# A change to a kernel

A Trainium2 kernel in Tile. Each change is traced through the code before it is run; then its result is given, and at the end why.

## The inputs

From the reference program:

~~~python
D_MODEL = 1024
BATCH = 1
SEQ = 512
DEPTH = 2
M_HEADS = 4
M_HEAD_DIM = 128
M_WIDTH = M_HEADS * M_HEAD_DIM
M_CONV = 4
M_CHUNK = 128
M_INIT = -1e30
ROPE_DIM = 64
ROPE_THETA = 10000.0
S_HEADS = 8
S_HEAD_DIM = ROPE_DIM
S_WIDTH = S_HEADS * S_HEAD_DIM
S_KV_RANK = 256
IDX_HEADS = 4
IDX_DIM = ROPE_DIM
IDX_TOPK_MAX = 256
S_QBLOCK = 64
DA_HEADS = 4
DA_HEAD_DIM = ROPE_DIM
DA_V_DIM = 2 * DA_HEAD_DIM
DA_WIDTH = DA_HEADS * DA_V_DIM
DA_QBLOCK = 128
N_BRANCH = 3
BRANCH_WIDTH = 512
FF_DIM = ((8 * D_MODEL + 3 * 256 - 1) // (3 * 256)) * 256
EPS = 1e-6
_SEG_SIZES = (
    2 * M_WIDTH,
    M_WIDTH,
    M_WIDTH,
    2 * M_HEADS,
    S_WIDTH,
    S_KV_RANK,
    IDX_HEADS * IDX_DIM,
    IDX_DIM,
    IDX_HEADS,
    2 * DA_HEADS * DA_HEAD_DIM,
    2 * DA_HEADS * DA_HEAD_DIM,
    DA_WIDTH,
    N_BRANCH * D_MODEL,
)
IN_COLS = sum(_SEG_SIZES)
EXPAND = 2
D_INNER = EXPAND * D_MODEL
NEG = -1e30
A_WIDTH = D_INNER // 2
POOL_SIZES = (2, 4, 8, 16)
B_GROUPS = 4
def setup_inputs(seed=0):
    out = dict(first_inputs(seed))
    for name, value in second_inputs(seed + 1).items():
        if name != "x":
            out[name + "_2"] = value
    return out
def setup_inputs(seed=0):
    import zlib
    import numpy as np
    out = dict(_drawn_inputs(seed))
    spreads = {}
    factors = {'b_gate': 6.873,
     'mlstm_conv_b': 3.14,
     'mlstm_norm_g': 5.177,
     'dsa_kv_norm_g': 8.0,
     'dsa_q_norm_g': 8.0,
     'dsa_k_norm_g': 8.0,
     'diff_q_norm_g': 4.37,
     'diff_k_norm_g': 4.245,
     'diff_lambda': 4.205,
     'diff_out_norm_g': 3.55,
     'even_norm_2': 7.877,
     'even_pool_scale_2': 8.0,
     'even_bs_2': 8.0,
     'odd_norm_2': 8.0}
    for name, (base, spread) in spreads.items():
        noise = np.random.default_rng([zlib.crc32(name.encode()), seed]).standard_normal(out[name].shape)
        drawn = base * np.exp(spread * noise) if base else spread * noise
        out[name] = __import__('jax').numpy.asarray(drawn.astype(out[name].dtype))
    for name, factor in factors.items():
        out[name] = (out[name] * factor).astype(out[name].dtype)
    return out
~~~

## The kernel

This version passes the check below. Parts that the changes do not touch are left out, as marked.

~~~python
import math
from contextlib import ExitStack
import concourse.bass as bass
import concourse.tile as tile
from concourse import mybir
from concourse._compat import with_exitstack
from concourse.masks import make_identity
FT = mybir.dt.float32
FR = mybir.dt.float32r
AF = mybir.ActivationFunctionType
OP = mybir.AluOpType
AX = mybir.AxisListType
P = 128
D = 1024
T = 512
NT = T // P
KD = D // P
# ... lines 18 to 21 left out
C_MQK, C_MV, C_MO, C_IF, C_SQ, C_CKV, C_IK, C_DQ, C_DK, C_DV, C_G = (
    0, 1024, 1536, 2048, 2056, 2568, 3080, 3148, 3660, 4172, 4684)
SLOTS = 8
NDIL = 3
DILS = (1, 4, 16)
POOLS = (2, 4, 8, 16)
class Net:
    def __init__(self, ctx, tc, ins, out, dumps=None):
        self.tc, self.nc, self.ins, self.out = tc, tc.nc, ins, out
        self.dumps = dumps or {}
        self.n = 0
        pool = lambda name, **kw: ctx.enter_context(tc.tile_pool(name=name, bufs=1, **kw))
        self.cp = pool("cp")
        self.wp = pool("wp")
        self.sp = pool("sp")
        self.tp = pool("tp")
        self.pp = pool("pp", space=bass.MemoryType.PSUM)
        self.dp = pool("dp", space=bass.MemoryType.DRAM)
    def tile(self, pool, shape, tag, bufs, dt=FT):
# ... lines 41 to 51 stand in the diff
        return self.tile(self.tp, (P, n), "small", 40)
    def ps(self, tag="g", shape=(P, T)):
        return self.tile(self.pp, shape, tag, {"g": 4, "s": 2, "t": 2}[tag])
    def dump(self, name, ap):
        if name in self.dumps:
# ... lines 57 to 63 stand in the diff
            lo = self.tile(self.wp, (P, a, b), "wlo", 4, FR)
            f = lambda t: t.rearrange("p a b -> p (a b)")
# ... lines 66 to 68 left out
    def units(self, w, r0, nk, c0, n):
        step = max(1, 1024 // n)
        out = []
        for k in range(0, nk, step):
            kn = min(step, nk - k)
            src = w[r0 + k * P:r0 + (k + kn) * P, c0:c0 + n].rearrange("(k p) n -> p k n", p=P)
            hi, lo = self.unit(src, kn, n)
            out += [(hi[:, j, :], lo[:, j, :]) for j in range(kn)]
        return out
    def gemm(self, x, w, n, evac, side, tail):
        nc = self.nc
        nk = len(w)
        no = NT if side == "A" else n // P
        wide = n if side == "A" else T
        ps = [self.ps("g") for _ in range(no)]
        def step(k, o):
            xh, xl = x[k]
            wh, wl = w[k]
            s = slice(o * P, (o + 1) * P)
            if side == "A":
                ops = ((xh[:, s], wh), (xh[:, s], wl), (xl[:, s], wh))
            else:
                ops = ((wh[:, s], xh), (wh[:, s], xl), (wl[:, s], xh))
            for j, (a, b) in enumerate(ops):
                nc.tensor.matmul(ps[o][:, :wide], a, b, start=(k == 0 and j == 0), stop=(k == nk - 1 and j == 2))
        for k in range(nk - tail):
            for o in range(no):
                step(k, o)
# ... lines 97 to 103 stand in the diff
    def rstd(self, ss, n, count):
        nc = self.nc
        ms = self.small(n)
        nc.vector.tensor_scalar(ms, ss, 1.0 / count, EPS, op0=OP.mult, op1=OP.add)
        r = self.small(n)
# ... lines 109 to 120 stand in the diff
    def transpose4(self, srcs):
        tr = self.ps("t")
        for j, s in enumerate(srcs):
            self.nc.tensor.transpose(tr[:, j * P:(j + 1) * P], s, self.ident)
        return tr
    def setup(self):
        nc, ins = self.nc, self.ins
        cp = self.cp
# ... lines 129 to 132 left out
        self.xd = [ins["x"][0, i * P:(i + 1) * P, :] for i in range(NT)]
# ... lines 134 to 140 stand in the diff
        self.xT = [(self.xh[:, k, :], self.xl[:, k, :]) for k in range(KD)]
        self.master = cp.tile([P, T], FT, name="master")
        nc.gpsimd.memset(self.master, 0.0)
        self.tri = self.master[:, 3 * P:]
        nc.gpsimd.affine_select(self.tri, self.tri, pattern=[[-1, P]], compare_op=OP.is_ge, fill=NEG,
                                base=0, channel_multiplier=1)
# ... lines 147 to 152 left out
        self.last = cp.tile([P, P], FT, name="last")
        nc.gpsimd.memset(self.last, 0.0)
        nc.gpsimd.affine_select(self.last, self.last, pattern=[[0, P]], compare_op=OP.not_equal, fill=1.0,
# ... lines 156 to 163 stand in the diff
        xn = [self.tmp(), self.tmp()]
        ss = self.small(2)
# ... lines 166 to 174 left out
    def norm(self, g1d):
        gb = self.s4((P, D))
        self.bcast_load(gb, g1d)
        for i in range(NT):
            xn = self.normed(i, gb)
            for hf in range(2):
                tr = self.transpose4([xn[hf][:, j * P:(j + 1) * P] for j in range(4)])
                tr3 = tr.rearrange("p (k t) -> p k t", t=P)
                ks, ts = slice(hf * 4, hf * 4 + 4), slice(i * P, (i + 1) * P)
                self.split(self.xh[:, ks, ts], self.xl[:, ks, ts], tr3)
    @staticmethod
    def swapped(ap3):
# ... lines 187 to 210 stand in the diff
        self.bcast_load(g, g1d)
        nc.vector.tensor_mul(c, self.rc, g[:, None, :].to_broadcast([P, NT, 64]))
        for a, b in ((0, 32), (32, 0)):
# ... lines 214 to 221 stand in the diff
    def scores(self, ps, w, q, k, ts):
        nc = self.nc
        nc.tensor.matmul(ps[:, :w], q[0][:, ts], k[0][:, :w], start=True, stop=False)
        nc.tensor.matmul(ps[:, :w], q[0][:, ts], k[1][:, :w], start=False, stop=False)
# ... lines 226 to 232 stand in the diff
        return s
    def probs_T(self, p, w, dst):
        nc = self.nc
        tr = self.ps("t")
        for j in range(w // P):
            nc.tensor.transpose(tr[:, j * P:(j + 1) * P], p[:, j * P:(j + 1) * P], self.ident)
# ... lines 239 to 245 stand in the diff
            for h in range(4):
                ps = self.ps("s")
# ... lines 248 to 254 stand in the diff
                else:
                    nc.vector.scalar_tensor_tensor(wk, r[:, :w], iw[:, i, h:h + 1], wk, op0=OP.mult, op1=OP.add)
# ... lines 257 to 302 stand in the diff
                pr = []
                for c in range(2):
                    hp = slice(c * 64, c * 64 + 64)
# ... lines 306 to 309 left out
                r = self.small(2)
                nc.vector.reciprocal(r, tot)
# ... lines 312 to 322 stand in the diff
                ss = self.small(1)
# ... lines 324 to 328 left out
    def lam(self, lam2d, li):
# ... lines 330 to 337 left out
        nc.vector.reduce_sum(s, pr, axis=AX.X)
        nc.scalar.activation(s, s, AF.Exp)
        out = self.tile(self.tp, (P, 1), "lamn", 1)
# ... lines 341 to 347 stand in the diff
        nc.scalar.copy(z[:, 3:3 + T], ps)
        y = self.tmp()
        nc.vector.tensor_scalar(y, z[:, 0:T], cw[:, 0, j:j + 1], cb[:, j:j + 1], op0=OP.mult, op1=OP.add)
        for a in range(1, 4):
# ... lines 352 to 358 stand in the diff
        S = (P, NT, 4)
# ... lines 360 to 362 left out
        nc.scalar.activation(e, a, AF.Exp, scale=-1.0)
# ... lines 364 to 374 left out
        ps = self.ps("t")
        nc.tensor.matmul(ps[:, :16], self.upto, lf.rearrange("p a b -> p (a b)"), start=True, stop=True)
        b = self.tile(self.tp, S, "gb2", 2)
        c = self.tile(self.tp, S, "gb2", 2)
# ... lines 379 to 385 stand in the diff
        nc.vector.memset(mp, NEG)
        C = None
# ... lines 388 to 399 stand in the diff
            nc.vector.reduce_max(mm[:, 0:4], dm, axis=AX.X)
# ... lines 401 to 412 left out
            nc.vector.tensor_scalar(e[:, 12:16], mm[:, 4:8], -1.0, None, op0=OP.mult)
# ... lines 414 to 438 stand in the diff
                    nc.vector.tensor_add(den[:, h:h + 1], den[:, h:h + 1], it[:, P:P + 1])
                else:
# ... lines 441 to 449 stand in the diff
                    else:
                        nc.vector.scalar_tensor_tensor(newC[:, h, :], C[:, h, :], e[:, 4 + h:5 + h], cp[:, :P + 1],
                                                       op0=OP.mult, op1=OP.add)
                sq = self.tile(self.tp, (P, P), "sq", 2)
# ... lines 454 to 462 left out
            r = self.rstd(ss, 4, P)
# ... lines 464 to 470 stand in the diff
            for pr in range(2):
                hi, lo = yT.pairs[pr]
                self.split(hi[:, :, ts], lo[:, :, ts], tr3[:, pr * 2:pr * 2 + 2, :])
    def chunks(self, n):
        out = Chunks()
        for a in range(0, n, 2):
            w = min(2, n - a)
            hi, lo = self.s4((P, w, T), FR), self.s4((P, w, T), FR)
# ... lines 479 to 497 stand in the diff
        w = ins["w_in"][li]
        self.norm(ins["norm_mix_g"][li])
        cgs, sgs = self.lay((P, 4, NT, 64)), self.lay((P, 4, NT, 64))
        cs = {n: self.rope_gains(ins[f"{n}_norm_g"][li], cgs[:, j], sgs[:, j])
              for j, n in enumerate(("dsa_q", "dsa_k", "diff_q", "diff_k"))}
        gkv = self.tile(self.tp, (P, 256), "gkv", 1)
        self.bcast_load(gkv, ins["dsa_kv_norm_g"][li])
        gout = self.tile(self.tp, (P, P), "gout", 1)
        self.bcast_load(gout, ins["diff_out_norm_g"][li])
        lamn, keep = self.lam(ins["diff_lambda"][li], li)
        nc.vector.tensor_scalar(gout, gout, keep, None, op0=OP.mult)
        gm2 = self.tile(self.tp, (P, T), "gm2", 1)
        self.bcast_load(gm2, ins["mlstm_norm_g"][li].rearrange("h d -> (h d)"))
        nc.vector.tensor_scalar(gm2, gm2, 0.5, None, op0=OP.mult)
        ifb = self.tile(self.tp, (P, 8), "ifb", 1)
        self.bcast_load(ifb, ins["mlstm_gate_b"][li])
        bg = self.tile(self.tp, (P, 24), "bg", 1)
        self.columns(ins["b_gate"][li].rearrange("(j p) -> j p", p=P), 24, bg)
        nc.vector.tensor_scalar(bg, bg, 0.5, None, op0=OP.mult)
        cw = self.tile(self.tp, (P, 4, 8), "cw", 1)
        self.columns(ins["mlstm_conv_w"][li].rearrange("a (j p) -> (a j) p", p=P), 32, cw.rearrange("p a j -> p (a j)"))
        cb = self.tile(self.tp, (P, 8), "cb", 1)
        self.columns(ins["mlstm_conv_b"][li].rearrange("(j p) -> j p", p=P), 8, cb)
        ckvT = self.chunks(2)
        iqs = [self.s4((P, 2, T), FR) for _ in range(2)]
        ck_hi, ck_lo = ckvT.pairs[0]
        def evac(i, ps):
            ts = slice(i * P, (i + 1) * P)
            sq = self.tmp()
            ss = self.small(1)
            nc.scalar.activation(sq[:, :256], ps[:, :256], AF.Square, accum_out=ss)
            r = self.rstd(ss, 1, 256)
            nat = self.tmp((P, 4, P))
            nc.vector.scalar_tensor_tensor(nat[:, 0:2, :].rearrange("p a b -> p (a b)"), ps[:, :256], r, gkv,
                                           op0=OP.mult, op1=OP.mult)
            self.rope(nat[:, 2:4, :].rearrange("p a (b d) -> p (a b) d", d=64),
                      ps[:, 256:].rearrange("p (h d) -> p h d", d=64), self.rc[:, i, :], self.rs[:, i, :], 4)
            tr = self.transpose4([nat[:, j, :] for j in range(4)]).rearrange("p (a t) -> p a t", t=P)
            self.split(ck_hi[:, :, ts], ck_lo[:, :, ts], tr[:, 0:2, :])
            for pr in range(2):
                self.split(iqs[pr][:, 0, ts], iqs[pr][:, 1, ts], tr[:, 2 + pr, :])
        self.gemm(self.xT, self.units(w, 0, KD, C_CKV, T), T, evac, "A", KD)
        iks = self.s4((P, 2, T), FR)
        iw = self.tile(self.tp, (P, NT, 4), "iw", 1)
        gt = self.tile(self.tp, (P, NT, 8), "gt", 1)
        uw = self.tile(self.wp, (P, KD, 76), "wraw", 2)
        nc.sync.dma_start(uw[:, :, 0:68], w[:, C_IK:C_IK + 68].rearrange("(k p) n -> p k n", p=P))
        nc.sync.dma_start(uw[:, :, 68:76], w[:, C_IF:C_IF + 8].rearrange("(k p) n -> p k n", p=P))
        uh = self.tile(self.wp, (P, KD, 76), "whi", 4, FR)
        ul = self.tile(self.wp, (P, KD, 76), "wlo", 4, FR)
        self.split(uh, ul, uw)
        def evac(i, ps):
            ts = slice(i * P, (i + 1) * P)
            nat = self.tmp((P, 2, 64))
            self.rope(nat[:, 0:1, :], ps[:, None, 0:64], self.rc[:, i, :], self.rs[:, i, :], 1)
            nc.vector.tensor_copy(nat[:, 1, :], nat[:, 0, :])
            nc.vector.tensor_scalar(iw[:, i, :], ps[:, 64:68], 0.0625, None, op0=OP.mult)
            nc.vector.tensor_add(gt[:, i, :], ps[:, 68:76], ifb)
            tr = self.ps("t")
            nc.tensor.transpose(tr[:, :P], nat.rearrange("p a b -> p (a b)"), self.ident)
# ... lines 558 to 625 stand in the diff
        wg, wd = ins["w_gate_up"][li], ins["w_down"][li]
        for f0, fn in ((0, 12), (12, 10)):
            hT = self.chunks(fn)
            for g0 in range(0, fn, 4):
                gn = min(4, fn - g0)
                sg = [None] * gn
                def evac_g(o, ps):
                    th = self.tmp()
# ... lines 634 to 636 left out
                def evac_u(o, ps):
                    nc.vector.tensor_mul(sg[o], sg[o], ps)
                    self.split(*hT[g0 + o], sg[o])
# ... lines 640 to 646 stand in the diff
        out = self.chunks(KD) if last else None
        for g in range(2):
            th = [None] * 4
            def evac_g(o, ps):
                th[o] = self.tmp()
                j = br * KD + g * 4 + o
                nc.scalar.activation(th[o], ps, AF.Tanh, bias=bg[:, j:j + 1], scale=0.5)
            def evac_b(o, ps):
                j = g * 4 + o
                first = self.acc[j] is None
                if first:
                    if j % 2 == 0:
                        self.acct = self.s4()
                    self.acc[j] = self.acct[:, j % 2, :]
                t = self.acc[j] if first else th[o]
                nc.vector.scalar_tensor_tensor(t, th[o], 1.0, ps, op0=OP.add, op1=OP.mult)
                if not first:
                    nc.vector.tensor_add(self.acc[j], self.acc[j], t)
                if last:
                    self.split(*out[j], self.acc[j])
            self.gemm(self.xT, self.units(ins["w_in"][li], 0, KD, C_G + br * D + g * T, T), T, evac_g, "B", 4)
            self.gemm(y, self.units(ins["w_branch"][li, br], 0, 4, g * T, T), T, evac_b, "B", 4)
        return out
    def even(self):
        nc, ins = self.nc, self.ins
        w = ins["even_w_in_2"][0]
        self.norm(ins["even_norm_2"][0])
        A = D
        v = [self.s4((P, A)) for _ in range(NT)]
        for half in range(2):
            def evac(i, ps):
                nc.scalar.copy(v[i][:, half * T:(half + 1) * T], ps)
# ... lines 679 to 685 stand in the diff
        bsb = self.lay((P, 4, P))
        self.bcast_load(bsb.rearrange("p g t -> p (g t)"), ins["even_bs_2"][0].rearrange("g t -> (g t)"))
        psc = self.tile(self.tp, (P, 8), "cb", 1)
        self.columns(ins["even_pool_scale_2"][0].rearrange("(j p) -> j p", p=P), 8, psc)
        inv = self.tile(self.tp, (P, 4, 16), "cw", 1)
# ... lines 691 to 695 left out
        for g in range(2):
            um = [None] * 4
            def evac_u(o, ps):
# ... lines 699 to 705 left out
                nc.vector.tensor_add(um[o].rearrange("p (n t) -> p n t", t=P), mx.rearrange("p (n t) -> p n t", t=P),
# ... lines 707 to 719 stand in the diff
            sg = [None] * 4
            def evac_a(o, ps):
                grp = g * 2 + o // 2
                win = POOLS[grp]
                pad = 16
                a = self.tile(self.tp, (P, T + pad), "pad", 2)
                nc.vector.memset(a[:, :pad], 0.0)
# ... lines 727 to 733 stand in the diff
                    cur, st = nx, st * 2
# ... lines 735 to 756 left out
    def odd(self):
        nc, ins = self.nc, self.ins
        w = ins["odd_w_in_2"][0]
# ... lines 760 to 766 stand in the diff
        offs = (0, 256, 256 + T)
        for sl in range(SLOTS):
            bias = self.lay((P, 256 + 2 * T))
            for g in range(NDIL):
                slope = float(2.0 ** (-8.0 * (g * SLOTS + sl + 1) / (NDIL * SLOTS)))
                c = slice(offs[g], offs[g + 1] if g < 2 else None)
                nc.vector.tensor_scalar(bias[:, c], dist[:, c], -slope / scale, None, op0=OP.mult)
            qk = [[None] * 3, [None] * 3]
            for part in range(2):
                st = [self.s4((P, 2, T), FR) for _ in range(NDIL)]
                def evac(o, ps):
# ... lines 778 to 785 stand in the diff
            sg = self.tmp()
            def evac_gc(o, ps):
# ... lines 788 to 794 stand in the diff
                ss = []
                for g in range(NDIL):
                    j0 = max(0, i - 1) if g == 0 else 0
                    wd = (i + 1 - j0) * P
                    bs = bias[:, (256 - wd if g == 0 else offs[g] + T - wd):(256 if g == 0 else offs[g] + T)]
# ... lines 800 to 816 stand in the diff
                                         start=(g == 0 and j == 0), stop=(g == 2 and j == wd // P - 1))
                t1 = self.small(1)
                nc.vector.reduce_sum(t1, tot, axis=AX.X)
                nc.vector.reciprocal(t1, t1)
                nc.scalar.activation(yn[:, i, :], yp[:, :P], AF.Copy, scale=t1)
# ... lines 822 to 828 stand in the diff
                     cw[:, 0:3, :].rearrange("p a j -> p (a j)"))
        y = self.chunks(8)
        for g in range(2):
# ... lines 832 to 835 left out
            def evac_x(o, ps):
                z = self.tile(self.tp, (P, T + 16), "pad", 2)
# ... lines 838 to 842 left out
                for a in range(1, 3):
                    nc.vector.scalar_tensor_tensor(t, z[:, a:a + T], cw[:, a, j:j + 1], t, op0=OP.mult, op1=OP.add)
# ... lines 845 to 851 stand in the diff
                self.split(*y[g * 4 + o], t)
# ... lines 853 to 856 left out
    def slot_units(self, w, part, sl):
        out = []
        for k in range(0, KD, 2):
            c0 = part * NDIL * D + sl * P
# ... lines 861 to 867 stand in the diff
                hi = self.tile(self.wp, (P, 2, 3 * P), "whi", 4, FR)
# ... lines 869 to 883 left out
class Chunks(list):
# ... lines 885 to 896 stand in the diff
    net.setup()
    for li in range(2):
# ... lines 899 to 914 left out
    dist = [np.where((d0 >= 0) & (d0 <= 128), d0, far)]
# ... lines 916 to 927 left out
def kernel(**inputs):
# ... lines 929 to 934 left out
    arrays, ins = {}, {}
    for n, a in given.items():
        arrays[f"in_{n}_dram"] = a
        ins[n] = nc.dram_tensor(f"in_{n}_dram", a.shape, mybir.dt.from_np(a.dtype), kind="ExternalInput").ap()
# ... lines 939 to 943 left out
~~~

## The check

Each version is built for the chip and then run in the instruction-level simulator with its race detector on. The run must end, and the outputs must be finite and agree with the reference within bounds. A version can fail by a data race, a semaphore race, a deadlock, NaN or inf, wrong values, a read of memory that it has not written, or a refusal by the build. The simulator fills memory that was never written with NaN and refuses most reads of bytes that still belong to an earlier tile. Tile gives a tile its slot at its first write; tiles of one tag take their slots in the order in which the code first writes them, while other ready work may be reordered; a deadlock over slots is found when the kernel is built.

## Change 1, to the kernel above

~~~diff
--- before.py
+++ after.py
@@ -41,11 +41,17 @@
         self.n += 1
         return pool.tile(list(shape), dt, name=f"{tag}_{self.n}", tag=tag, bufs=bufs)
     def s4(self, shape=(P, 2, T), dt=FT):
-        return self.tile(self.sp, shape, "s4", 18, dt)
+        return self.tile(self.sp, shape, "s4", 12, dt)
     def tmp(self, shape=(P, T), dt=FT):
-        return self.tile(self.tp, shape, "tmp", 6, dt)
-    def att(self, shape=(P, T), dt=FT):
-        return self.tile(self.tp, shape, "att", 6, dt)
+        return self.tile(self.tp, shape, "tmp", 7, dt)
+    def att(self, tag, shape=(P, T)):
+        return self.tile(self.tp, shape, f"a{tag}", {"s": 6, "pt": 3, "y": 2}[tag])
+    def ld(self, src, shape=(P, NT, P)):
+        t = self.tile(self.tp, shape, "ld", 5)
+        self.nc.scalar.dma_start(t, src)
+        return t
+    def scratch(self):
+        return self.tile(self.dp, (NT, P, T), "scr", 10)
     def lay(self, shape):
         return self.tile(self.cp, shape, "lay", 2)
     def small(self, n):
@@ -57,7 +63,7 @@
             self.nc.sync.dma_start(self.dumps[name], ap)
     def unit(self, src, a, b):
         nc = self.nc
-        with self.tc.high_priority(offset=400):
+        with self.tc.high_priority(offset=200000):
             raw = self.tile(self.wp, (P, a, b), "wraw", 2)
             nc.sync.dma_start(raw, src)
             hi = self.tile(self.wp, (P, a, b), "whi", 4, FR)
@@ -97,7 +103,8 @@
         for o in range(no):
             for k in range(max(0, nk - tail), nk):
                 step(k, o)
-            evac(o, ps[o])
+            with self.tc.high_priority(offset=100000):
+                evac(o, ps[o])
     def split(self, hi, lo, src):
         self.nc.scalar.activation(hi, src, AF.Copy)
         self.nc.vector.tensor_sub(lo, src, hi.bitcast(FT))
@@ -109,12 +116,12 @@
         nc.gpsimd.tensor_tensor(r, ms, self.nhalf[:, :n], op=OP.pow)
         return r
     def bcast_load(self, dst, src1d):
-        self.nc.gpsimd.dma_start(dst, bass.AP(tensor=src1d.tensor, offset=src1d.offset,
+        self.nc.sync.dma_start(dst, bass.AP(tensor=src1d.tensor, offset=src1d.offset,
                                               ap=[[0, P]] + [list(q) for q in src1d.ap]))
     def columns(self, src2d, rows, dst):
         nc = self.nc
         t = self.tmp((P, P))
-        nc.gpsimd.dma_start(t[:rows, :], src2d)
+        nc.sync.dma_start(t[:rows, :], src2d)
         tr = self.ps("t")
         nc.tensor.transpose(tr[:, :rows], t[:rows, :], self.ident[:rows, :rows])
         nc.vector.tensor_copy(dst, tr[:, :rows])
@@ -134,7 +141,7 @@
         self.x = []
         for i in range(NT):
             t = self.s4((P, D))
-            nc.scalar.dma_start(t, self.xd[i])
+            nc.sync.dma_start(t, self.xd[i])
             self.x.append(t)
         self.xh = cp.tile([P, KD, T], FR, name="xh")
         self.xl = cp.tile([P, KD, T], FR, name="xl")
@@ -156,8 +163,8 @@
                                 base=-(P - 1), channel_multiplier=1)
         self.rc = cp.tile([P, NT, 64], FT, name="rc")
         self.rs = cp.tile([P, NT, 64], FT, name="rs")
-        nc.gpsimd.dma_start(self.rc, ins["rope_c"].rearrange("(i p) d -> p i d", p=P))
-        nc.gpsimd.dma_start(self.rs, ins["rope_s"].rearrange("(i p) d -> p i d", p=P))
+        nc.sync.dma_start(self.rc, ins["rope_c"].rearrange("(i p) d -> p i d", p=P))
+        nc.sync.dma_start(self.rs, ins["rope_s"].rearrange("(i p) d -> p i d", p=P))
     def normed(self, i, gb):
         nc = self.nc
         x = self.x[i]
@@ -187,24 +194,24 @@
         v = ap3.rearrange("p h (t d) -> p h t d", t=2)
         return bass.AP(tensor=v.tensor, offset=v.offset + 32,
                        ap=[list(q) for q in v.ap][:2] + [[-32, 2], [1, 32]])
-    def rope(self, out3, z3, c2, s2, h):
-        nc = self.nc
-        t1 = self.tmp((P, h, 64))
-        t2 = self.tmp((P, h, 64))
-        nc.vector.tensor_mul(t1, z3, c2[:, None, :].to_broadcast([P, h, 64]))
+    def rope(self, out3, z3, c2, s2, h, t2=None):
+        nc = self.nc
+        t2 = self.tmp((P, h, 64)) if t2 is None else t2
         s4 = s2.rearrange("p (o t d) -> p o t d", o=1, t=2).to_broadcast([P, h, 2, 32])
         nc.vector.tensor_mul(t2.rearrange("p h (t d) -> p h t d", t=2), self.swapped(z3), s4)
-        nc.vector.tensor_add(out3, t1, t2)
-    def head_norm_rope(self, ps, out3, c2, s2):
-        nc = self.nc
-        sq = self.tmp()
+        nc.vector.tensor_mul(out3, z3, c2[:, None, :].to_broadcast([P, h, 64]))
+        nc.vector.tensor_add(out3, out3, t2)
+    def head_norm_rope(self, ps, c2, s2):
+        nc = self.nc
+        h3 = lambda t: t.rearrange("p (h d) -> p h d", d=64)
+        sq, zn = self.tmp(), self.tmp()
         nc.scalar.activation(sq, ps, AF.Square)
         ss = self.small(8)
-        nc.vector.reduce_sum(ss, sq.rearrange("p (h d) -> p h d", d=64), axis=AX.X)
+        nc.vector.reduce_sum(ss, h3(sq), axis=AX.X)
         r = self.rstd(ss, 8, 64)
-        zn = self.tmp((P, 8, 64))
-        nc.vector.tensor_mul(zn, ps.rearrange("p (h d) -> p h d", d=64), r[:, :, None].to_broadcast([P, 8, 64]))
-        self.rope(out3, zn, c2, s2, 8)
+        nc.vector.tensor_mul(h3(zn), h3(ps), r[:, :, None].to_broadcast([P, 8, 64]))
+        self.rope(h3(zn), h3(zn), c2, s2, 8, h3(sq))
+        return zn
     def rope_gains(self, g1d, c, s):
         nc = self.nc
         g = self.tile(self.tp, (P, 64), "g64", 2)
@@ -214,8 +221,11 @@
             nc.vector.tensor_mul(s[:, :, a:a + 32], self.rs[:, :, a:a + 32],
                                  g[:, None, b:b + 32].to_broadcast([P, NT, 32]))
         return c, s
-    def pair_stack(self, nat, pair):
-        tr = self.transpose4([nat[i].rearrange("p h d -> p (h d)")[:, pair * P:(pair + 1) * P] for i in range(NT)])
+    def pair_load(self, scr, pair):
+        return self.ld(scr[:, :, pair * P:(pair + 1) * P].rearrange("i p c -> p i c"))
+    def pair_stack(self, scr, pair):
+        nat = self.pair_load(scr, pair)
+        tr = self.transpose4([nat[:, i, :] for i in range(NT)])
         st = self.s4(dt=FR)
         self.split(st[:, 0, :], st[:, 1, :], tr)
         return st
@@ -226,7 +236,7 @@
         nc.tensor.matmul(ps[:, :w], q[1][:, ts], k[0][:, :w], start=False, stop=True)
     def softmax(self, ps, w, bias, scale, total):
         nc = self.nc
-        s = self.att()
+        s = self.att("s")
         m = self.small(1)
         nc.vector.tensor_tensor_reduce(s[:, :w], ps[:, :w], bias, -scale, BIG, op0=OP.add, op1=OP.min, accum_out=m)
         nc.scalar.activation(s[:, :w], s[:, :w], AF.Exp, bias=m, scale=-1.0, accum_out=total)
@@ -239,7 +249,7 @@
         nc.scalar.copy(dst[:, :w], tr[:, :w])
     def indexer(self, iq, ik, iw):
         nc = self.nc
-        bias = [self.tri]
+        out = []
         for i in range(1, NT):
             w = (i + 1) * P
             wk = self.tile(self.tp, (P, w), "tk", 3)
@@ -248,7 +258,7 @@
                 pr, hp = h // 2, slice((h % 2) * 64, (h % 2) * 64 + 64)
                 self.scores(ps, w, [iq[pr][hp, a, :] for a in range(2)], [ik[hp, a, :] for a in range(2)],
                             slice(i * P, (i + 1) * P))
-                r = self.att()
+                r = self.att("s")
                 nc.scalar.activation(r[:, :w], ps[:, :w], AF.Relu)
                 if h == 0:
                     nc.vector.tensor_scalar(wk, r[:, :w], iw[:, i, 0:1], 0.0, op0=OP.mult, op1=OP.add)
@@ -257,46 +267,49 @@
             dg = wk[:, i * P:w]
             nc.gpsimd.affine_select(dg, dg, pattern=[[-1, P]], compare_op=OP.is_ge, fill=-BIG,
                                     base=0, channel_multiplier=1)
+            out.append(wk)
+        return out
+    def topk(self, score):
+        nc = self.nc
+        for wk in score:
             for _ in range(16):
                 m8 = self.small(8)
                 nc.vector.max(m8, wk)
                 nc.vector.match_replace(wk, m8, wk, -3.4e38)
             nc.vector.tensor_scalar(wk, wk, -3.35e38, NEG, op0=OP.is_gt, op1=OP.mult)
-            bias.append(wk)
-        return bias
+        return [self.tri] + score
     def dsa(self, q, k, v, bias, yT):
         nc = self.nc
         for pair in range(4):
             qs, ks = self.pair_stack(q, pair), self.pair_stack(k, pair)
-            y = self.att((P, NT, P))
+            vn = self.pair_load(v, pair)
+            y = self.att("y", (P, NT, P))
             for i in range(NT):
                 w = (i + 1) * P
-                tot = self.small(2)
-                yp = self.ps("s")
                 for c in range(2):
                     hp = slice(c * 64, c * 64 + 64)
                     ps = self.ps("s")
                     self.scores(ps, w, [qs[hp, a, :] for a in range(2)], [ks[hp, a, :] for a in range(2)],
                                 slice(i * P, (i + 1) * P))
-                    p = self.softmax(ps, w, bias[i], 0.125, tot[:, c:c + 1])
-                    pt = self.att()
+                    tot = self.small(1)
+                    p = self.softmax(ps, w, bias[i], 0.125, tot)
+                    pt = self.att("pt")
                     self.probs_T(p, w, pt)
-                    h = pair * 2 + c
+                    yp = self.ps("t")
                     for j in range(i + 1):
-                        nc.tensor.matmul(yp[:, c * 64:c * 64 + 64], pt[:, j * P:(j + 1) * P], v[j][:, h, :],
+                        nc.tensor.matmul(yp[:, :64], pt[:, j * P:(j + 1) * P], vn[:, j, hp],
                                          start=(j == 0), stop=(j == i))
-                r = self.small(2)
-                nc.vector.reciprocal(r, tot)
-                nc.vector.tensor_mul(y[:, i, :].rearrange("p (c d) -> p c d", d=64),
-                                     yp[:, :P].rearrange("p (c d) -> p c d", d=64),
-                                     r[:, :, None].to_broadcast([P, 2, 64]))
+                    r = self.small(1)
+                    nc.vector.reciprocal(r, tot)
+                    nc.scalar.activation(y[:, i, hp], yp[:, :64], AF.Copy, scale=r)
             tr = self.transpose4([y[:, i, :] for i in range(NT)])
             self.split(yT[pair][0], yT[pair][1], tr)
     def diff(self, q, k, v, lamn, gout, yT):
         nc = self.nc
         for h in range(4):
             qs, ks = self.pair_stack(q, h), self.pair_stack(k, h)
-            y = self.att((P, NT, P))
+            vn = self.pair_load(v, h)
+            y = self.att("y", (P, NT, P))
             for i in range(NT):
                 w = (i + 1) * P
                 tot = self.small(2)
@@ -312,11 +325,11 @@
                 kap = self.small(1)
                 nc.vector.tensor_scalar(kap, r[:, 1:2], tot[:, 0:1], lamn, op0=OP.mult, op1=OP.mult)
                 nc.vector.scalar_tensor_tensor(pr[0][:, :w], pr[1][:, :w], kap, pr[0][:, :w], op0=OP.mult, op1=OP.add)
-                pt = self.att()
+                pt = self.att("pt")
                 self.probs_T(pr[0], w, pt)
-                yp = self.ps("s")
+                yp = self.ps("t")
                 for j in range(i + 1):
-                    nc.tensor.matmul(yp[:, :P], pt[:, j * P:(j + 1) * P], v[j][:, h * P:(h + 1) * P],
+                    nc.tensor.matmul(yp[:, :P], pt[:, j * P:(j + 1) * P], vn[:, j, :],
                                      start=(j == 0), stop=(j == i))
                 nc.scalar.activation(y[:, i, :], yp[:, :P], AF.Copy, scale=r[:, 0:1])
                 sq = self.tile(self.tp, (P, P), "sq", 2)
@@ -341,7 +354,7 @@
         nc.vector.tensor_sub(out, s[:, 1:2], s[:, 0:1])
         nc.vector.tensor_scalar(out, out, -init, None, op0=OP.add)
         return out, 1.0 - init
-    def conv_silu(self, ps, cw, cb, j, dst):
+    def conv_silu(self, ps, cw, cb, j):
         nc = self.nc
         z = self.tile(self.tp, (P, T + 16), "pad", 2)
         nc.vector.memset(z[:, :3], 0.0)
@@ -352,7 +365,8 @@
             nc.vector.scalar_tensor_tensor(y, z[:, a:a + T], cw[:, a, j:j + 1], y, op0=OP.mult, op1=OP.add)
         th = self.tmp()
         nc.scalar.activation(th, y, AF.Tanh, scale=0.5)
-        nc.vector.scalar_tensor_tensor(dst, th, 1.0, y, op0=OP.add, op1=OP.mult)
+        nc.vector.scalar_tensor_tensor(th, th, 1.0, y, op0=OP.add, op1=OP.mult)
+        return th
     def gates_if(self, gt):
         nc = self.nc
         f = gt[:, :, 4:8]
@@ -379,7 +393,7 @@
         nc.vector.tensor_copy(b, ps[:, :16].rearrange("p (a b) -> p a b", b=4))
         nc.vector.tensor_sub(c, gt[:, :, 0:4], b)
         return c, b
-    def mlstm(self, q, k, kn, v, og, c, b, yT):
+    def mlstm(self, q, k, v, og, c, b, yT):
         nc = self.nc
         dh = P ** -0.5
         mp = self.small(4)
@@ -388,12 +402,19 @@
         for n in range(NT):
             ts = slice(n * P, (n + 1) * P)
             cn, bn = c[:, n, :], b[:, n, :]
-            dg = self.att((P, 4, P))
+            qn, kT = (self.ld(a[:, :, ts].rearrange("h p t -> p h t")) for a in (q, k))
+            vn = self.ld(v[n], (P, T))
+            on = self.ld(og[n], (P, T))
+            if n < NT - 1:
+                tr = self.transpose4([kT[:, h, :] for h in range(4)])
+                kn = self.att("s", (P, 4, P))
+                nc.scalar.copy(kn.rearrange("p h d -> p (h d)"), tr)
+            dg = self.att("pt", (P, 4, P))
             nc.vector.tensor_mul(dg, self.ident[:, None, :].to_broadcast([P, 4, P]),
                                  cn[:, :, None].to_broadcast([P, 4, P]))
             cb = self.ps("s")
             nc.tensor.matmul(cb, self.ones, dg.rearrange("p h s -> p (h s)"), start=True, stop=True)
-            dm = self.att((P, 4, P))
+            dm = self.att("s", (P, 4, P))
             nc.vector.tensor_add(dm, cb.rearrange("p (h s) -> p h s", s=P),
                                  self.tri[:, None, :].to_broadcast([P, 4, P]))
             mm = self.small(8)
@@ -414,25 +435,25 @@
             nc.scalar.activation(e, e, AF.Exp)
             den = self.small(4)
             ss = self.small(4)
-            y = self.att((P, 4, P))
+            y = self.att("y", (P, 4, P))
             for h in range(4):
                 nc.scalar.activation(dm[:, h, :], dm[:, h, :], AF.Exp, bias=nm[:, h:h + 1])
                 sp = self.ps("s")
-                nc.tensor.matmul(sp[:, :P], q[:, h, ts], k[:, h, ts], start=True, stop=True)
+                nc.tensor.matmul(sp[:, :P], qn[:, h, :], kT[:, h, :], start=True, stop=True)
                 nc.vector.scalar_tensor_tensor(dm[:, h, :], sp[:, :P], 0.25 * dh, dm[:, h, :], op0=OP.mult, op1=OP.mult,
                                                accum_out=den[:, h:h + 1])
             tr = self.transpose4([dm[:, h, :] for h in range(4)])
-            wt = self.att()
+            wt = self.att("pt")
             nc.scalar.copy(wt, tr)
             if n < NT - 1:
-                newC = self.tile(self.tp, (P, 4, P + 1), "tk", 3)
+                newC = self.tile(self.tp, (P, 4, P + 1), "mc", 2)
             for h in range(4):
                 hs = slice(h * P, (h + 1) * P)
                 num = self.ps("s")
-                nc.tensor.matmul(num[:, :P], wt[:, hs], v[n][:, hs], start=True, stop=True)
+                nc.tensor.matmul(num[:, :P], wt[:, hs], vn[:, hs], start=True, stop=True)
                 if n > 0:
                     qc = self.ps("s")
-                    nc.tensor.matmul(qc[:, :P + 1], q[:, h, ts], C[:, h, :], start=True, stop=True)
+                    nc.tensor.matmul(qc[:, :P + 1], qn[:, h, :], C[:, h, :], start=True, stop=True)
                     it = self.tile(self.tp, (P, P + 1), "inter", 2)
                     nc.scalar.activation(it, qc[:, :P + 1], AF.Copy, scale=e[:, 8 + h:9 + h])
                     nc.vector.tensor_add(y[:, h, :], num[:, :P], it[:, :P])
@@ -441,9 +462,9 @@
                     nc.vector.tensor_copy(y[:, h, :], num[:, :P])
                 if n < NT - 1:
                     kw = self.tile(self.tp, (P, P), "kw", 2)
-                    nc.vector.tensor_scalar(kw, kn[h][:, n, :], e[:, h:h + 1], 0.25 * dh, op0=OP.mult, op1=OP.mult)
+                    nc.vector.tensor_scalar(kw, kn[:, h, :], e[:, h:h + 1], 0.25 * dh, op0=OP.mult, op1=OP.mult)
                     cp = self.ps("t")
-                    nc.tensor.matmul(cp[:, :P], kw, v[n][:, hs], start=True, stop=True)
+                    nc.tensor.matmul(cp[:, :P], kw, vn[:, hs], start=True, stop=True)
                     nc.tensor.matmul(cp[:, P:P + 1], kw, self.ones[:, 0:1], start=True, stop=True)
                     if n == 0:
                         nc.vector.tensor_copy(newC[:, h, :], cp[:, :P + 1])
@@ -464,7 +485,7 @@
             f = self.small(4)
             nc.vector.tensor_mul(f, r, rd)
             for h in range(4):
-                nc.vector.scalar_tensor_tensor(y[:, h, :], y[:, h, :], f[:, h:h + 1], og[n][:, h * P:(h + 1) * P],
+                nc.vector.scalar_tensor_tensor(y[:, h, :], y[:, h, :], f[:, h:h + 1], on[:, h * P:(h + 1) * P],
                                                op0=OP.mult, op1=OP.mult)
             tr = self.transpose4([y[:, h, :] for h in range(4)])
             tr3 = tr.rearrange("p (h t) -> p h t", t=P)
@@ -479,19 +500,19 @@
             out.pairs.append((hi, lo))
             out += [(hi[:, j, :], lo[:, j, :]) for j in range(w)]
         return out
-    def project(self, src, w, r0, scale):
+    def project(self, src, w, r0, scale, keep=True):
         nc = self.nc
         n = len(src)
         old = self.xd
         self.xd = [self.tile(self.dp, (P, D), "xd", 8) for _ in range(NT)]
-        self.x = [self.s4((P, D)) for _ in range(NT)]
+        self.x = [self.s4((P, D)) for _ in range(NT)] if keep else None
         for half in range(2):
             c = slice(half * T, (half + 1) * T)
             def evac(i, ps):
-                t = self.x[i][:, c]
-                nc.scalar.dma_start(t, old[i][:, c])
+                t = self.x[i][:, c] if keep else self.tmp()
+                nc.sync.dma_start(t, old[i][:, c])
                 nc.vector.scalar_tensor_tensor(t, ps, scale, t, op0=OP.mult, op1=OP.add)
-                nc.scalar.dma_start(self.xd[i][:, c], t)
+                nc.sync.dma_start(self.xd[i][:, c], t)
             self.gemm(src, self.units(w, r0, n, half * T, T), T, evac, "A", 4)
     def layer(self, li):
         nc, ins = self.nc, self.ins
@@ -558,68 +579,63 @@
             self.split(iks[:, 0, ts], iks[:, 1, ts], tr[:, :P])
         self.gemm(self.xT, [(uh[:, k, :], ul[:, k, :]) for k in range(KD)], 76, evac, "A", KD)
         def heads(name):
-            nat = [self.s4((P, 2, 8, 64)) for _ in range(2)]
-            nat = [nat[i // 2][:, i % 2] for i in range(NT)]
+            scr = self.scratch()
             def evac(i, ps):
-                self.head_norm_rope(ps, nat[i], cs[name][0][:, i, :], cs[name][1][:, i, :])
-            return nat, evac
+                nc.sync.dma_start(scr[i], self.head_norm_rope(ps, cs[name][0][:, i, :], cs[name][1][:, i, :]))
+            return scr, evac
         def plain():
-            nat = [self.s4((P, 2, T)) for _ in range(2)]
-            nat = [nat[i // 2][:, i % 2] for i in range(NT)]
+            scr = self.scratch()
             def evac(i, ps):
-                nc.scalar.copy(nat[i], ps)
-            return nat, evac
-        q, ev = heads("dsa_q")
-        self.gemm(self.xT, self.units(w, 0, KD, C_SQ, T), T, ev, "A", 4)
-        bias = self.indexer(iqs, iks, iw)
+                nat = self.tmp()
+                nc.scalar.copy(nat, ps)
+                nc.sync.dma_start(scr[i], nat)
+            return scr, evac
+        def convs(part):
+            scr = self.scratch()
+            def evac(o, ps):
+                nc.sync.dma_start(scr[o], self.conv_silu(ps, cw, cb, part * 4 + o))
+            return scr, evac
+        def out_gate():
+            scr = self.scratch()
+            def evac(i, ps):
+                og = self.tmp()
+                nc.scalar.activation(og, ps, AF.Tanh, scale=0.5)
+                nc.vector.scalar_tensor_tensor(og, og, 1.0, gm2, op0=OP.add, op1=OP.mult)
+                nc.sync.dma_start(scr[i], og)
+            return scr, evac
+        def segment(col, made, side="A"):
+            scr, ev = made
+            self.gemm(self.xT, self.units(w, 0, KD, col, T), T, ev, side, 4)
+            return scr
         wkv = ins["dsa_w_kv_up"][li]
-        k, ev = heads("dsa_k")
+        score = self.indexer(iqs, iks, iw)
+        dq = segment(C_DQ, heads("diff_q"))
+        sk, ev = heads("dsa_k")
         self.gemm(ckvT, self.units(wkv, 0, 2, 0, T), T, ev, "A", 2)
-        v, ev = plain()
+        sv, ev = plain()
         self.gemm(ckvT, self.units(wkv, 0, 2, T, T), T, ev, "A", 2)
-        v = [t.rearrange("p (h d) -> p h d", d=64) for t in v]
-        self.acc = [None] * KD
-        yb = self.chunks(4)
-        self.dsa(q, k, v, bias, yb)
-        self.dump(f"yb{li}", yb.pairs[0][0].bitcast(FT))
-        q, ev = heads("diff_q")
-        self.gemm(self.xT, self.units(w, 0, KD, C_DQ, T), T, ev, "A", 4)
-        k, ev = heads("diff_k")
-        self.gemm(self.xT, self.units(w, 0, KD, C_DK, T), T, ev, "A", 4)
-        v, ev = plain()
-        self.gemm(self.xT, self.units(w, 0, KD, C_DV, T), T, ev, "A", 4)
-        self.branch(li, 1, yb, bg)
+        dk = segment(C_DK, heads("diff_k"))
+        dv = segment(C_DV, plain())
         yc = self.chunks(4)
-        self.diff(q, k, v, lamn, gout, yc)
+        self.diff(dq, dk, dv, lamn, gout, yc)
         self.dump(f"yc{li}", yc.pairs[0][0].bitcast(FT))
-        mq = [self.s4((P, 2, T)) for _ in range(2)]
-        mk = [self.s4((P, 2, T)) for _ in range(2)]
-        kn = [self.s4((P, 2, NT, P)) for _ in range(2)]
-        def evac_qk(part):
-            def evac(o, ps):
-                dst = (mq, mk)[part][o // 2][:, o % 2, :]
-                self.conv_silu(ps, cw, cb, part * 4 + o, dst)
-                if part:
-                    tr = self.transpose4([dst[:, n * P:(n + 1) * P] for n in range(NT)])
-                    nc.scalar.copy(kn[o // 2][:, o % 2].rearrange("p a b -> p (a b)"), tr)
-            return evac
-        self.gemm(self.xT, self.units(w, 0, KD, C_MQK, T), T, evac_qk(0), "B", 4)
-        self.gemm(self.xT, self.units(w, 0, KD, C_MQK + T, T), T, evac_qk(1), "B", 4)
-        v, ev = plain()
-        self.gemm(self.xT, self.units(w, 0, KD, C_MV, T), T, ev, "A", 4)
-        og = [self.s4((P, 2, T)) for _ in range(2)]
-        og = [og[i // 2][:, i % 2] for i in range(NT)]
-        def evac(i, ps):
-            nc.scalar.activation(og[i], ps, AF.Tanh, scale=0.5)
-            nc.vector.scalar_tensor_tensor(og[i], og[i], 1.0, gm2, op0=OP.add, op1=OP.mult)
-        self.gemm(self.xT, self.units(w, 0, KD, C_MO, T), T, evac, "A", 4)
-        self.branch(li, 2, yc, bg)
+        mq = segment(C_MQK, convs(0), "B")
+        mk = segment(C_MQK + T, convs(1), "B")
+        mv = segment(C_MV, plain())
+        og = segment(C_MO, out_gate())
         ya = self.chunks(4)
         c, b = self.gates_if(gt)
-        sel = lambda t, h: t[h // 2][:, h % 2, :]
-        self.mlstm(HeadSel(mq), HeadSel(mk), [kn[h // 2][:, h % 2] for h in range(4)], v, og, c, b, ya)
+        self.mlstm(mq, mk, mv, og, c, b, ya)
         self.dump(f"ya{li}", ya.pairs[0][0].bitcast(FT))
-        mT = self.branch(li, 0, ya, bg, last=True)
+        sq = segment(C_SQ, heads("dsa_q"))
+        self.acc = [None] * KD
+        bias = self.topk(score)
+        self.branch(li, 2, yc, bg)
+        yb = self.chunks(4)
+        self.dsa(sq, sk, sv, bias, yb)
+        self.dump(f"yb{li}", yb.pairs[0][0].bitcast(FT))
+        self.branch(li, 0, ya, bg)
+        mT = self.branch(li, 1, yb, bg, last=True)
         self.project(mT, ins["w_out"][li], 0, 0.5)
         self.dump(f"xm{li}", self.x[0])
         self.norm(ins["norm_ffn_g"][li])
@@ -640,7 +656,7 @@
                 col = (f0 + g0) * P
                 self.gemm(self.xT, self.units(wg, 0, KD, col, gn * P), gn * P, evac_g, "B", 8 if g0 == f0 == 0 else 4)
                 self.gemm(self.xT, self.units(wg, 0, KD, FF + col, gn * P), gn * P, evac_u, "B", 4)
-            self.project(hT, wd, f0 * P, 0.5)
+            self.project(hT, wd, f0 * P, 0.5, keep=f0 > 0)
         self.dump(f"x{li}", self.x[0])
     def branch(self, li, br, y, bg, last=False):
         nc, ins = self.nc, self.ins
@@ -679,7 +695,7 @@
             self.gemm(self.xT, self.units(w, 0, KD, 3 * A + half * T, T), T, evac, "A", KD if half == 0 else 4)
         wst = self.lay((P, 4, P))
         wsr = self.tmp((P, 4, P))
-        nc.gpsimd.dma_start(wsr, ins["even_ws_2"][0].rearrange("g t s -> t g s"))
+        nc.sync.dma_start(wsr, ins["even_ws_2"][0].rearrange("g t s -> t g s"))
         nc.gpsimd.affine_select(wsr, wsr, pattern=[[0, 4], [-1, P]], compare_op=OP.is_ge, fill=0.0,
                                 base=0, channel_multiplier=1)
         nc.scalar.copy(wst.rearrange("p g t -> p (g t)"), self.transpose4([wsr[:, g, :] for g in range(4)]))
@@ -707,13 +723,13 @@
                                      bsb[:, grp:grp + 1, :].to_broadcast([P, NT, P]))
                 nc.vector.tensor_mul(um[o], um[o], ps)
             def evac_g(o, ps):
-                t = self.att()
+                t = self.att("s")
                 silu2(t, ps)
                 nc.vector.tensor_mul(t, t, um[o])
                 self.split(*y[g * 4 + o], t)
             self.gemm(self.xT, self.units(w, 0, KD, 2 * A + g * T, T), T, evac_u, "B", 4)
             self.gemm(self.xT, self.units(w, 0, KD, 4 * A + g * T, T), T, evac_g, "B", 4)
-        self.project(y, ins["even_w_out_2"][0], D, 0.5)
+        self.project(y, ins["even_w_out_2"][0], D, 0.5, keep=False)
         y = self.chunks(8)
         for g in range(2):
             pooled = self.chunks(4)
@@ -727,7 +743,7 @@
                 nc.scalar.copy(a[:, pad:], ps)
                 cur, st = a, 1
                 while st < win:
-                    nx = self.att((P, T + pad))
+                    nx = self.tmp((P, T + pad))
                     if 2 * st < win:
                         nc.vector.memset(nx[:, :pad], 0.0)
                     nc.vector.tensor_add(nx[:, pad:], cur[:, pad:], cur[:, pad - st:pad - st + T])
@@ -760,7 +776,7 @@
         self.norm(ins["odd_norm_2"][0])
         scale = P ** -0.5
         dist = self.lay((P, 256 + 2 * T))
-        nc.gpsimd.dma_start(dist, ins["dist"])
+        nc.sync.dma_start(dist, ins["dist"])
         o1 = 3 * NDIL * D
         wo = ins["odd_w_out_2"][0]
         y = self.chunks(8)
@@ -778,8 +794,7 @@
                     self.split(st[o][:, 0, :], st[o][:, 1, :], ps)
                     qk[part][o] = st[o]
                 self.gemm(self.xT, self.slot_units(w, part, sl), 3 * P, evac, "B", 8 if sl == part == 0 else 4)
-            v = [self.s4((P, 2, 3, P)) for _ in range(2)]
-            v = [v[i // 2][:, i % 2] for i in range(NT)]
+            v = [self.tile(self.tp, (P, NDIL, P), "ld", 5) for _ in range(NT)]
             def evac_v(i, ps):
                 nc.scalar.copy(v[i].rearrange("p g d -> p (g d)"), ps[:, :3 * P])
             self.gemm(self.xT, self.slot_units(w, 2, sl), 3 * P, evac_v, "A", 4)
@@ -788,7 +803,7 @@
                 nc.scalar.activation(sg, ps, AF.Tanh, scale=0.5)
                 nc.vector.scalar_tensor_tensor(sg, sg, 1.0, ps, op0=OP.add, op1=OP.mult)
             self.gemm(self.xT, self.units(w, 0, KD, o1 + sl * P, P), P, evac_gc, "B", 4)
-            yn = self.att((P, NT, P))
+            yn = self.att("y", (P, NT, P))
             for i in range(NT):
                 ts = slice(i * P, (i + 1) * P)
                 mins = self.small(3)
@@ -800,17 +815,17 @@
                     ps = self.ps("s")
                     kk = [qk[1][g][:, a, j0 * P:] for a in range(2)]
                     self.scores(ps, wd, [qk[0][g][:, a, :] for a in range(2)], kk, ts)
-                    s = self.att()
+                    s = self.att("s")
                     nc.vector.tensor_tensor_reduce(s[:, :wd], ps[:, :wd], bs, -scale, BIG, op0=OP.add, op1=OP.min,
                                                    accum_out=mins[:, g:g + 1])
                     ss.append((s, wd, j0))
                 m = self.small(1)
                 nc.vector.tensor_reduce(m, mins, axis=AX.X, op=OP.min)
                 tot = self.small(3)
-                yp = self.ps("s")
+                yp = self.ps("t")
                 for g, (s, wd, j0) in enumerate(ss):
                     nc.scalar.activation(s[:, :wd], s[:, :wd], AF.Exp, bias=m, scale=-1.0, accum_out=tot[:, g:g + 1])
-                    pt = self.att()
+                    pt = self.att("pt")
                     self.probs_T(s, wd, pt)
                     for j in range(wd // P):
                         nc.tensor.matmul(yp[:, :P], pt[:, j * P:(j + 1) * P], v[j0 + j][:, g, :],
@@ -822,7 +837,7 @@
             tr = self.transpose4([yn[:, i, :] for i in range(NT)])
             nc.vector.tensor_mul(sg, sg, tr)
             self.split(*y[sl], sg)
-        self.project(y, wo, 0, 0.5)
+        self.project(y, wo, 0, 0.5, keep=False)
         o2 = o1 + D
         cw = self.tile(self.tp, (P, 4, 8), "cw", 1)
         self.columns(ins["odd_conv_w_2"][0].rearrange("a (j p) -> (a j) p", p=P), 24,
@@ -845,7 +860,7 @@
             def evac_b(o, ps):
                 nc.vector.tensor_mul(ct[o], ct[o], ps)
             def evac_g(o, ps):
-                t = self.att()
+                t = self.att("s")
                 nc.scalar.activation(t, ps, AF.Tanh, scale=0.5)
                 nc.vector.scalar_tensor_tensor(t, t, 1.0, ps, op0=OP.add, op1=OP.mult)
                 nc.vector.tensor_mul(t, t, ct[o])
@@ -861,7 +876,7 @@
             src = w[k * P:(k + 2) * P, part * NDIL * D:(part + 1) * NDIL * D]
             src = src.rearrange("(k p) (g c) -> p k g c", p=P, c=D)[:, :, :, sl * P:(sl + 1) * P]
             nc = self.nc
-            with self.tc.high_priority(offset=400):
+            with self.tc.high_priority(offset=200000):
                 raw = self.tile(self.wp, (P, 2, 3, P), "wraw", 2)
                 for kk in range(2):
                     nc.sync.dma_start(raw[:, kk], src[:, kk])
@@ -885,12 +900,6 @@
     def __init__(self):
         super().__init__()
         self.pairs = []
-class HeadSel:
-    def __init__(self, tiles):
-        self.tiles = tiles
-    def __getitem__(self, ix):
-        _, h, ts = ix
-        return self.tiles[h // 2][:, h % 2, ts]
 @with_exitstack
 def network(ctx: ExitStack, tc: tile.TileContext, ins, out, dumps=None):
     net = Net(ctx, tc, ins, out, dumps)
~~~

### Trace

1. The hunks in order, without judgement.
 - Allocators: `s4` goes from 18 slots to 12 and `tmp` from 6 to 7. `att` splits into `as` 6, `apt` 3, `ay` 2. New are `ld` (5 slots of 2 KiB) and `scr` (DRAM, 10).
 - `unit`, `slot_units`, `gemm`: priority offsets change, and `evac` gets 100000.
 - `bcast_load`, `columns`, `setup`, `even`, `odd`: DMAs move to `nc.sync`.
 - `rope`, `head_norm_rope`: work in place in `zn` and reuse `sq`.
 - `pair_load`, `pair_stack`: read heads back from `scr`.
 - `indexer` is split from `topk`. `dsa` and `diff` put `yp` on PSUM tag `t`.
 - `mlstm`: loads q, k, v, o by `ld`; `kn` comes from a transpose; `newC` moves to tag `mc`.
 - `project`: new `keep`. `layer`: segments go through DRAM and the branches run in the order 2, 0, 1.
 - `odd`: `v` moves from `s4` to `ld`. `HeadSel` goes.

2. Space. `s4` gives back 6×4096 = 24576 bytes. Added are `tmp` 7×2112−6×2048 = 2496, `att` 11×2048−6×2112 = 9856, `ld` 10240 and `mc` 2×2080 = 4160; `tk` drops 96. The net is about +2.0 KiB. The total cannot be formed because other tiles are in left-out lines, and the growth is small. No finding.

3. In-place rope. `tensor_mul(t2, swapped(z3), s4)` reads `zn` before `tensor_mul(out3, z3, ...)` overwrites it, both on `nc.vector`, and the accesses are tracked. `sq` is reused as `t2` after `reduce_sum` read it. The elementwise in-place multiply has identical input and output patterns, so no partial overlap arises. Closed by `tensor_add(out3, out3, t2)` coming last.

4. DRAM scratch. Which `scratch` calls does a layer make? The calls are diff_q, dsa_k, sv, diff_k, dv, mq, mk, mv, og, dsa_q: ten. Each `scr[i]` is written for i = 0..3 before any `pair_load` or `ld` reads it. For `convs`, `scr[o]` is head by channel by time, and `a[:, :, ts].rearrange("h p t -> p h t")` reads it that way. Closed.

5. `yp` on tag `t`. In `dsa` the live `t` tiles are `tr` in `probs_T` and `yp`, two slots. `tr` is released by the copy into `pt` before `yp` is needed. In `odd`, `yp` is held across three `probs_T` calls, so `yp` plus one `tr` fill the two slots, and each `tr` frees by its copy before the next. Closed.

6. `s4` in the first part of a layer. `chunks(n)` makes n/2 pairs of hi and lo, so `chunks(4)` is 4 tiles and `chunks(8)` is 8. At `branch(li, 2, yc)`: yc 4, ya 4, accumulators 4, which is 12 of 12. It fits.

7. `dsa` with ya 4 and accumulators 4 live. At pair 3, yb also holds 4, so `qs` and `ks` have no slot. Is that a cycle? ya is freed by `branch(li, 0, ya)`, which is later code but does not depend on `dsa`: its non-first path uses `t = th[o]`, tags `tmp`, `g` and weights, and no new `s4`. That ready work can move ahead, frees ya, and pair 3 goes on. Closed.

8. `branch(li, 1, yb, bg, last=True)`. At j = 6 the live tiles are yb 4, one accumulator, out 6, plus a new hi and lo, which is 13. The lo waits for yb. The last readers of yb are the o = 3 matmuls, which need only a `g` bank that the `evac_g` Tanh already freed. They run, yb frees, and the lo is written. Closed.

9. `project(mT, ...)` with `keep=True`: mT 8 plus x 4 is 12. Fits.

10. Feed-forward, `f0 = 0`: `hT` is `chunks(12)`, 12 tiles, with x already free after `norm`. The project has `keep=False` and its evac uses `tmp`. Fits exactly.

11. Feed-forward, `f0 = 12`, `fn = 10`: `hT` is 5 pairs, 10 tiles. The call is `self.project(hT, wd, f0 * P, 0.5, keep=f0 > 0)`, so `keep` is true and `self.x` makes 4 more `s4` tiles. 10+4 = 14 against 12. Does something free two of them? In half 0, `evac(0)` and `evac(1)` load x[0] and x[1] by `nc.sync.dma_start(t, old[i][:, c])`, bringing the count to 12. `evac(2)` needs a slot for x[2].
 - Every `hT` tile is read again in half 1 by `step(k, o)` for all o = 0..3, so none is released before half 1's o = 2 and o = 3 matmuls.
 - Those write `ps[2]` and `ps[3]` of tag `g`, which has 4 banks: `{"g": 4, ...}`. Half 0's `ps[2]` and `ps[3]` still hold two, because their reader, `scalar_tensor_tensor(t, ps, scale, t, ...)`, waits for x[2] and x[3].
 - Half 1's `ps[0]` and `ps[1]` take the two freed banks, and `ps[2]` cannot get one.
 The circle is x[2] → `hT` release → half 1 `ps[2]` → half 0 evac 2 → x[2]. No reordering breaks it. With 18 slots, 14 fitted.

12. Does the same count fail elsewhere? In `odd`, `y = self.chunks(8)` has all 8 tiles first written by the end of slot `sl = 6` (pair 3 begins with y[6]). At `sl = 7`, `st` for q needs 3 and for k needs 3, so 8+6 = 14. Slots remain for q's three and one k.
 - The i = 0 scores need all three k tiles, and q and k stay live to i = 3.
 - y frees only in `self.project(y, wo, 0, 0.5, keep=False)`, which itself needs y[7], produced by `sl = 7`. This is a second circle.
 - Moving `v` to `ld` saves 2 of the old 16, not enough for 12.

13. Other places. The `ld` slots in `mlstm` are 4 of 5 per chunk and free as the chunk ends. `tk` holds three score tiles until `dsa`, and `newC` moved to `mc`, so it no longer competes. `topk` writes those tiles in place after `indexer`. These close.

14. Weighing. The movement through DRAM and the new names hold. The cut of `s4` to 12 does not: the second feed-forward project needs 14, and so does the last slot of `odd`. Both are certain on every schedule, and a slot deadlock is found while the kernel is built, before the simulator can meet a wrong value. The forecast is a deadlock over `s4` slots, met in program order at the `f0 = 12` project of the first layer.

Verdict before the run: it deadlocks (chance of passing: 4 in 100).

### Result

The version deadlocked.

~~~text
DeadlockException: Deadlock detected!
Tile pad_2471_10584 (needed by I-10585, InstMemset from kernel.py::360) is waiting for a slot of tag 'pad' of pool 'tp' (bufs=2); all of that tag's slots are held by pad_2465_10536, pad_2468_10560.
Tile s4_1824_8063 (needed by I-8213, InstDMACopy from kernel.py::513) is waiting for a slot of tag 's4' of pool 'sp' (bufs=12); all of that tag's slots are held by s4_1718_7367, s4_1719_7368, s4_1720_7369, s4_1721_7370, s4_1722_7371, s4_1723_7372, s4_1724_7373, s4_1725_7374, s4_1726_7375, s4_1727_7376, s4_1822_8061, s4_1823_8062.
Tile g_1862_8263 (needed by I-8271, InstMatmult from kernel.py::99) is waiting for a slot of tag 'g' of pool 'pp' (bufs=4); all of that tag's slots are held by g_1843_8097, g_1844_8098, g_1860_8261, g_1861_8262.
Tile wraw_1927_8578 (needed by I-8579, InstDMACopy from kernel.py::68) is waiting for a slot of tag 'wraw' of pool 'wp' (bufs=2); all of that tag's slots are held by wraw_1857_8255, wraw_1924_8572.
Tile whi_1858_8257 (needed by I-8259, InstActivation from kernel.py::72) is waiting for a slot of tag 'whi' of pool 'wp' (bufs=4); all of that tag's slots are held by whi_1846_8233, whi_1849_8239, whi_1852_8245, whi_1855_8251.
If the tiles on a line above must be live at the same time, raise bufs= for their tag or give some of them another tag.
  line 949, in kernel: with tile.TileContext(nc) as tc:
~~~

## Trying a fix

Step 11 found it: s4_1718 to s4_1727 are the ten hT tiles, s4_1822 and s4_1823 are x[0] and x[1], and s4_1824 is x[2], loaded at line 513; g_1862 waits behind it. Step 12's fourteen in odd need the same cure: fewer chunks per project.

~~~diff
--- before.py
+++ after.py
@@ -641,5 +641,5 @@
         self.norm(ins["norm_ffn_g"][li])
         wg, wd = ins["w_gate_up"][li], ins["w_down"][li]
-        for f0, fn in ((0, 12), (12, 10)):
+        for f0, fn in ((0, 8), (8, 8), (16, 6)):
             hT = self.chunks(fn)
             for g0 in range(0, fn, 4):
@@ -657,5 +657,5 @@
                 self.gemm(self.xT, self.units(wg, 0, KD, col, gn * P), gn * P, evac_g, "B", 8 if g0 == f0 == 0 else 4)
                 self.gemm(self.xT, self.units(wg, 0, KD, FF + col, gn * P), gn * P, evac_u, "B", 4)
-            self.project(hT, wd, f0 * P, 0.5, keep=f0 > 0)
+            self.project(hT, wd, f0 * P, 0.5, keep=f0 == 16)
         self.dump(f"x{li}", self.x[0])
     def branch(self, li, br, y, bg, last=False):
@@ -780,7 +780,8 @@
         o1 = 3 * NDIL * D
         wo = ins["odd_w_out_2"][0]
-        y = self.chunks(8)
         offs = (0, 256, 256 + T)
         for sl in range(SLOTS):
+            if sl % 4 == 0:
+                y = self.chunks(4)
             bias = self.lay((P, 256 + 2 * T))
             for g in range(NDIL):
@@ -837,6 +838,7 @@
             tr = self.transpose4([yn[:, i, :] for i in range(NT)])
             nc.vector.tensor_mul(sg, sg, tr)
-            self.split(*y[sl], sg)
-        self.project(y, wo, 0, 0.5, keep=False)
+            self.split(*y[sl % 4], sg)
+            if sl % 4 == 3:
+                self.project(y, wo, (sl - 3) * P, 0.5, keep=False)
         o2 = o1 + D
         cw = self.tile(self.tp, (P, 4, 8), "cw", 1)
~~~

The last feed-forward project now holds 6 + 4 = 10 s4 tiles, the earlier ones 8, and odd at most 4 + 6 = 10, all within 12. No pool grows in SBUF. The extra projects only regroup fp32 sums. The main risk is a count in left-out lines of even or odd that the first deadlock hid. Chance of passing: 77 in 100.

The patched version passed the check.

The run confirms that both regroupings fit twelve `s4` slots, though neither was tested alone, and the patched version was not run on a chip. The patch cures the fault and keeps the change's 12 slots and `ld` moves. It adds one residual pass through `xd` per feed-forward block and one in `odd`. "odd at most 4 + 6 = 10" holds for the slot loop; the later `self.chunks(8)` meets left-out lines.

## Why change 1 failed

The rule: a tile needs a free slot of its tag at its first write, and a slot comes free only when its holder's last use, here its last reader, has run. Here those readers wait, through the PSUM banks, on the very tile that asks. Before the change 18 slots stood against at most 12 + 4 = 16 in the feed-forward projects, and 8 + 6 + 2 = 16 in the slot loop of `odd`.

On a chip. The build stops while the instructions are being ordered, so no program exists and nothing reaches a chip.

The trace in hindsight. The forecast was right, and step 11 decided it.

Step 5 is false in "held across three `probs_T` calls": `yp` takes its slot at its first matmul, after the first of those calls, so it spans two; its conclusion is unaffected.

Step 12's second fault in `odd` recounts correctly but was never met in a run: the first build stopped at the feed-forward project, and the patched version had both places mended.

Steps 7 and 8, the closest `s4` doubts, stand unchanged in the patched version, whose pass settles them for the check. Step 2 formed no total, since other tiles are in left-out lines; the patched version keeps the same pools and built.

To carry over. When a change cuts the slots of a shared tag, count at every phase the tiles that must be live together, the last loop trip and the tiles added by a flag such as `keep` included. Where the count exceeds the slots, check whether any held tile's last use can run before the waiting tile is written.
